# A change to a kernel

A Trainium2 kernel in raw Bass. Each change is traced through the code before it is run; then its result is given, and at the end why.

## The inputs

From the reference program:

~~~python
D_MODEL = 1024
BATCH = 1
SEQ = 2048
DEPTH = 1
DEC_BATCH = 1
DEC_SEQ = 64
PAST_LEN = 1024
CHUNK = 64
A_HEADS = 6
A_HEAD_DIM = 64
A_WIDTH = A_HEADS * A_HEAD_DIM
A_PAST_CHUNKS = 8
A_PAST_ROWS = A_PAST_CHUNKS * CHUNK
A_BAND = A_PAST_ROWS + CHUNK
A_REL_MIN = -(CHUNK - 1)
A_REL_MAX = 128
A_REL_SIZE = A_REL_MAX - A_REL_MIN + 1
ATT_SCALE = A_HEAD_DIM ** -0.5
B_HEADS = 6
B_HEAD_DIM = 64
B_WIDTH = B_HEADS * B_HEAD_DIM
B_GROUPS = 2
B_HPG = B_HEADS // B_GROUPS
B_STATE = 128
B_CONV = 4
B_CONV_DIM = B_WIDTH + 2 * B_GROUPS * B_STATE
SSD_CHUNK = 128
C_GROUPS = 4
C_GROUP_DIM = 64
C_WIDTH = C_GROUPS * C_GROUP_DIM
C_CHUNK = 128
D_MIX = A_WIDTH + B_WIDTH + C_WIDTH
IN_SIZES = (A_WIDTH, A_WIDTH, A_WIDTH, B_WIDTH, B_CONV_DIM, B_HEADS, C_WIDTH, C_WIDTH)
N_IN = 3 * A_WIDTH + B_WIDTH + B_CONV_DIM + B_HEADS + 2 * C_WIDTH
D_FF = 2816
FFN_CONV = 3
DN_ALPHA = (2 * DEPTH) ** 0.25
DN_BETA = (8 * DEPTH) ** -0.25
LN_EPS = 1e-5
RMS_EPS = 1e-5
~~~

The reference program's inputs, by name, type and shape:

~~~text
x_prompt: float32 [1, 2048, 1024]
x_sample: float32 [1, 64, 1024]
cache_attn_k: float32 [1, 1, 512, 6, 64]
cache_attn_v: float32 [1, 1, 512, 6, 64]
state_ssm: float32 [1, 1, 6, 64, 128]
state_ssm_conv: float32 [1, 1, 3, 896]
state_ffn_conv: float32 [1, 1, 2, 5632]
ln_in_g: float32 [1024]
ln_in_b: float32 [1024]
w_in: float32 [1, 1024, 2950]
attn_rel_bias: float32 [1, 6, 192]
ssm_conv_w: float32 [1, 4, 896]
ssm_conv_b: float32 [1, 896]
ssm_dt_bias: float32 [1, 6]
ssm_a_log: float32 [1, 6]
ssm_d: float32 [1, 6]
gmlp_w: float32 [1, 4, 128, 128]
gmlp_b: float32 [1, 4, 128]
mix_norm_g: float32 [1, 1024]
w_out: float32 [1, 1024, 1024]
ln1_g: float32 [1, 1024]
ln1_b: float32 [1, 1024]
ffn_w_in: float32 [1, 1024, 5632]
ffn_conv_w: float32 [1, 3, 5632]
ffn_conv_b: float32 [1, 5632]
ffn_w_out: float32 [1, 2816, 1024]
ln2_g: float32 [1, 1024]
ln2_b: float32 [1, 1024]
~~~

## The kernel

This version passes the check below. Parts that the changes do not touch are left out, as marked.

~~~python
import math
from contextlib import ExitStack
import concourse.bass as bass
from concourse import mybir
F32 = mybir.dt.float32
F32R = mybir.dt.float32r
ALU = mybir.AluOpType
ACT = mybir.ActivationFunctionType
P = 128
D = 1024
KD = D // P
SEQ = 2048
NSMP = 64
ROWS = SEQ + NSMP
NT = SEQ // P
CACHE = 512
HEADS = 6
HD = 64
AW = HEADS * HD
STATE = 128
XBC = AW + 4 * STATE
NXBC = XBC // P
CW = 256
CG = 4
DFF = 2816
# ... lines 26 to 30 left out
WIN = CACHE + P
# ... lines 32 to 36 left out
MO_AT = 102272
# ... lines 38 to 44 left out
def tile_rows(t):
    if isinstance(t, int):
        return slice(t * P, t * P + (NSMP if t == NT else P))
    return bass.ds(t * P, P)
def n_rows(t):
    return NSMP if isinstance(t, int) and t == NT else P
class Place:
    def __init__(self, nc, ctx, stage):
        self.nc, self.ctx, self.stage = nc, ctx, stage
    def sb(self, name, shape, dt=F32):
        return self.ctx.enter_context(self.nc.sbuf_tensor(f"{self.stage}_{name}", shape, dt))
    def here(self):
        return -(-self.nc.sbuf_base // 32) * 32
    def over(self, name, at, shape, dt=F32):
        return self.nc.alloc_sbuf_tensor_at(f"{self.stage}_{name}", shape, dt, offset=at)
    def ps(self, name, shape):
        return self.ctx.enter_context(self.nc.psum_tensor(f"{self.stage}_{name}", shape, F32))
    def sem(self, name):
        return self.nc.alloc_semaphore(f"{self.stage}_{name}")
def bc_row(ap1d, n):
    return ap1d.rearrange("(a n) -> a n", a=1).to_broadcast([P, n])
# ... lines 66 to 74 left out
def project_rows(nc, d):
    d["sbuf_base"] = nc.sbuf_base
    d["steps"] = {name: nc.alloc_sbuf_tensor(f"dt_{name}", [P, NT + 1, HEADS], F32)
                  for name in ("dt", "dta", "ncum", "ecum", "dts", "etot")}
    with nc.cleanup_on_exit(), ExitStack() as ctx:
        m = Place(nc, ctx, "pr")
        cols = [(V0, 512), (V0 + 512, 256), (G0, CW), (DT0, HEADS + CW)]
        at = [0, 512, 768, 1024]
        NW = 1024 + HEADS + CW
        raw_at = m.here()
        w_raw = m.sb("w_raw", [P, KD, NW])
# ... lines 86 to 99 left out
        ident = m.sb("ident", [P, P])
# ... lines 101 to 104 left out
        w_loaded = [m.sem(f"w_loaded{k}") for k in range(KD)]
# ... lines 106 to 117 left out
        next_loaded = [m.sem(f"next_loaded{k}") for k in range(4)]
# ... lines 119 to 122 left out
        def tiles(eng, step, then=None, before_last=None, behind_loop=None):
            step(0, 0, 0)
            step(1, 1, 0)
            if then:
                then()
            with eng.Fori(1, 7) as i:
                step(2 * i, 0, i)
                step(2 * i + 1, 1, i)
            if behind_loop:
                behind_loop()
            for t in (14, 15, 16):
                if t == NT and before_last:
                    before_last()
                step(t, t % 2, t // 2)
        with nc.Block() as block:
# ... lines 138 to 160 left out
                    sp.dma_start(d["z_rows"][tile_rows(t), :], z_out[:n, p, :]).then_inc(y_stored[p], 16)
                    sp.dma_start(d["uv_rows"][tile_rows(t), :], uv_out[:n, p, :]).then_inc(y_stored[p], 16)
# ... lines 163 to 168 left out
            def _(pool):
# ... lines 170 to 192 left out
                def load_next(k):
                    rows = slice(k * P, (k + 1) * P)
                    pool.dma_start(d["pf_w_raw"][:, k, 0:2 * AW], d["w_in"][rows, 0:2 * AW]).then_inc(next_loaded[k], 16)
                    pool.dma_start(d["pf_w_raw"][:, k, 2 * AW:], d["w_in"][rows, X0:X0 + XBC]).then_inc(next_loaded[k], 16)
# ... lines 197 to 360 left out
def project_features(nc, d):
    NC_, steps = NT + 1, d["steps"]
    with nc.cleanup_on_exit(), ExitStack() as ctx:
# ... lines 364 to 369 left out
        W = PFW
        dt, dta, ncum, ecum, dts, etot = (steps[name] for name in ("dt", "dta", "ncum", "ecum", "dts", "etot"))
        raw_at = m.here()
        assert raw_at == d["raw_at"]
        w_raw, w_raw_place = d["pf_w_raw"], m.sb("w_raw_place", [P, 4, W])
        xt, xt_place = d["pf_xt"], m.sb("xt_place", [P, 2, KD, GN])
        dt_bias, a_row = m.sb("dt_bias", [P, HEADS]), m.sb("a_row", [P, HEADS])
        bias = m.over("bias", raw_at, [P, HEADS, WIN])
# ... lines 378 to 383 left out
        d.update(at_q=at_q, at_k=at_k, at_v=at_v)
# ... lines 385 to 393 left out
        NV = 8 * NXBC
        ident, vec_rows, vecs = m.sb("ident", [P, P]), m.sb("vec_rows", [NV, P]), m.sb("vecs", [P, 8, NXBC])
# ... lines 396 to 399 left out
        w_loaded = [m.sem(f"w_loaded{k}") for k in range(4)]
# ... lines 401 to 405 left out
        chain_done, exp_done, dta_all_done, cum_done, ncum_done, decay_done = (m.sem("chain_done"), m.sem("exp_done"), m.sem("dta_all_done"),
                                                                              m.sem("cum_done"), m.sem("ncum_done"), m.sem("decay_done"))
# ... lines 408 to 421 left out
        def groups(eng, step, then=None):
# ... lines 423 to 446 left out
        def scale(j):
# ... lines 448 to 452 left out
        with nc.Block() as block:
# ... lines 454 to 597 left out
            def _(dve):
# ... lines 599 to 660 left out
                def time_steps():
# ... lines 662 to 680 left out
                    dve.memset(dta[NSMP:, NT, :], 0.0).then_inc(dta_all_done, 1)
                groups(dve, step, time_steps)
                dve.wait_ge(cum_done, 1)
# ... lines 684 to 686 left out
                dve.tensor_tensor(num[:], ncum[:], ps_y[:, 6, P:P + NC_ * HEADS].rearrange("p (t h) -> p t h", h=HEADS),
                                  ALU.add).then_inc(ncum_done, 1)
                dve.wait_ge(exp_done, 3)
# ... lines 690 to 692 left out
            def _(pe):
                def step(g, p, i):
# ... lines 695 to 704 left out
                    if first:
                        for k in range(KD):
# ... lines 707 to 711 left out
                            if k == 1:
                                pe.wait_ge(ident_done, 1)
                                pe.wait_ge(vec_loaded, 48)
                                pe.transpose(ps_y[:, 7, 0:NV], vec_rows[:], ident[0:NV, 0:NV]).then_inc(vec_turned, 1)
# ... lines 716 to 730 left out
                pe.matmul(ps_y[:, 6, P:P + NC_ * HEADS], ones[:], flat, start=True, stop=True).then_inc(cum_done, 1)
                pe.wait_ge(conv_done, NXBC * (NG + 1))
                for e, rows in enumerate((halo[:].rearrange("p a b -> p (a b)"), halo_smp.rearrange("p a b -> p (a b)"))):
                    last = pe.transpose(ps_y[0:3 * NXBC, 7, e * P:(e + 1) * P], rows, ident[:])
                last.then_inc(states_turned, 1)
class Band:
# ... lines 737 to 748 left out
        return (k if k < CACHE // P else NT) if self.smp else self.first() + k
    def key_blocks(self, k, n):
# ... lines 751 to 756 stand in the diff
        bias, bias_place = d["bias"], m.sb("bias_place", [P, HEADS, WIN])
        q, q_place = d["at_q"], m.sb("q_place", [P, 2, HEADS, P])
        kr, v_all, kv_place = d["at_k"], d["at_v"], m.sb("kv_place", [P, NT + 1, 5 * AW])
        v = v_all[:, :, 4 * AW:]
        q_smp = m.sb("q_smp", [P, HEADS, NSMP], F32R)
        cache = m.sb("cache", [P, 4, HEADS, 2, HD])
        ident, ident_r = m.sb("ident", [P, P]), m.sb("ident_r", [P, HD], F32R)
        s = m.sb("s", [P, 3, WIN])
        pt = m.sb("pt", [P, 2, 5, P])
# ... lines 766 to 771 stand in the diff
        zero_done, ident_done, ident_r_done = m.sem("zero_done"), m.sem("ident_done"), m.sem("ident_r_done")
        cache_loaded, cache_turned, cache_hi_done, cache_lo_done = (
            m.sem("cache_loaded"), m.sem("cache_turned"), m.sem("cache_hi_done"), m.sem("cache_lo_done"))
        loaded = [m.sem("loaded0"), m.sem("loaded1")]
        smp_loaded = m.sem("smp_loaded")
        s_done, biased, ntop_done, exp_done = m.sem("s_done"), m.sem("biased"), m.sem("ntop_done"), m.sem("exp_done")
# ... lines 778 to 786 stand in the diff
                step(Band(t - 1) if t else None, Band(t), Band(t + 1) if t < NT else None, t % 2)
            for t in range(LOOP0):
                straight(t)
            with eng.Fori(LOOP0 // 2, LOOP1 // 2) as i:
                for p in range(2):
                    t = 2 * i + p
                    step(Band(t - 1), Band(t), Band(t + 1), p)
            if before_last:
                before_last()
            for t in range(LOOP1, NT + 1):
                straight(t)
        def heads(eng, step, before_last=None):
# ... lines 799 to 804 left out
            tiles(eng, tile_step, before_last)
# ... lines 806 to 816 left out
        def col(t):
            return slice(t, t + 1) if isinstance(t, int) else bass.ds(t, 1)
        def keys(e, h, blk, n=P):
            at = 2 * AW * e + h * P
            return kr[:, blk, at:at + n]
        def load_keys(eng, b, p):
            done = smp_loaded if b.smp else loaded[p]
            cols, blk = tile_rows(b.t), col(b.t)
            for e, part in enumerate(("qk_hi", "qk_lo")):
                for at in (0, HD):
                    k_part = kr[at:at + HD, blk, 2 * AW * e:2 * AW * (e + 1)].rearrange("p a (h c) -> p (a h) c", c=P)[:, :, :b.nq]
                    eng.dma_start(k_part.bitcast(F32), by_head[part][:, HEADS:, cols]).then_inc(done, 16)
            eng.dma_start(v[:b.nq, blk, :], d["v_rows"][cols, :].rearrange("(a p) w -> p a w", a=1)).then_inc(done, 16)
        with nc.Block() as block:
            @block.sync
            def _(sp):
                def load(b, p):
                    load_queries(sp, b, p)
                    if not (isinstance(b.t, int) and b.t <= READY):
                        load_keys(sp, b, p)
                load_keys(sp, Band(READY), READY % 2)
                def step(before, cur, after, p):
                    if after is not None and not (isinstance(after.t, int) and after.t == 1):
                        wait_if(sp, s_done, HEADS * cur.t)
                        alone(sp) if not isinstance(cur.t, int) else None
                        load(after, 1 - p)
# ... lines 843 to 845 left out
                tiles(sp, step, load_cache_v)
# ... lines 847 to 853 stand in the diff
                def move_caches():
# ... lines 855 to 858 left out
                    pool.dma_start(d["prompt_v"], d["v_rows"][SEQ - 512:SEQ, :]).then_inc(caches_stored, 16)
                    pool.dma_start(d["sample_v"], d["v_rows"][SEQ:ROWS, :]).then_inc(caches_stored, 16)
                    pool.dma_start(d["sample_gmlp_v"], d["uv_rows"][SEQ:ROWS, CW:]).then_inc(caches_stored, 16)
                def store_o(b, p):
                    pool.wait_ge(o_done, HEADS * (b.t + 1))
                    alone(pool)
                    pool.dma_start(d["mixed"][tile_rows(b.t), 0:AW], o[:b.nq, p, :]).then_inc(o_stored[p], 16)
                def step(before, cur, after, p):
                    if before is not None:
# ... lines 868 to 878 stand in the diff
                dve.tensor_copy(ident_r[:], ident[:, 0:HD]).then_inc(ident_r_done, 1)
                def add_bias(x):
# ... lines 881 to 888 left out
                    dve.tensor_tensor_reduce(out=s[:b.nq, h % 3, :b.width], in0=ps_s[:b.nq, par, :b.width],
                                             in1=bias[:b.nq, h, b.col0:b.col0 + b.width], scale=1.0, scalar=-3e38,
                                             op0=ALU.add, op1=ALU.max, accum_out=top[:b.nq, h:h + 1]).then_inc(biased, 1)
# ... lines 892 to 894 left out
                def normalise(x):
                    b, p, h = x
                    n, par = HEADS * b.t + h, h % 2
                    if h == 0 and not (isinstance(b.t, int) and b.t < 2):
                        dve.wait_ge(o_stored[p], tile_count(b, p, 16))
# ... lines 900 to 935 left out
                for b in range(5):
                    n = P if b < 4 else NSMP
                    dve.wait_ge(rows_turned, b + 1)
                    src = ps_s[:n, b // 2, (b % 2) * 512:(b % 2) * 512 + AW] if b < 4 else ps_t[:n, 0:AW]
                    dve.tensor_copy(k_rows[:n, b, :], src).then_inc(rows_done, 1)
            @block.scalar
            def _(act):
                def exp(x):
# ... lines 944 to 946 left out
                    act.activation(s[:b.nq, h % 3, :b.width], s[:b.nq, h % 3, :b.width], ACT.Exp,
                                   bias=ntop[:b.nq, h:h + 1],
                                   accum_out=total[:b.nq, h:h + 1]).then_inc(exp_done, 1)
# ... lines 950 to 968 left out
            def _(pe):
                pe.wait_ge(ident_done, 1)
                def score(x):
                    b, p, h = x
                    n, par = HEADS * b.t + h, h % 2
                    if h == 0:
                        if b.smp:
                            pe.wait_ge(smp_loaded, 16 * 8)
                        elif not (isinstance(b.t, int) and b.t < 2):
                            pe.wait_ge(loaded[p], loads(b, p))
# ... lines 979 to 987 left out
                def turn(x):
                    b, p, h = x
                    n, par = HEADS * b.t + h, h % 2
                    pe.wait_ge(exp_done, n + 1)
                    wait_if(pe, pt_done, n)
                    for k in range(b.nb):
                        w = b.block_rows(k)
                        at = k * P if k < NFIRST else REST + (k - NFIRST) * P
# ... lines 996 to 1025 left out
                def turn_cache():
                    pe.wait_ge(cache_loaded, 16 * 8)
                    pe.wait_ge(o_done, HEADS * LOOP1 - 1)
                    for h in range(HEADS):
                        wait_if(pe, cache_lo_done, h - 1)
                        for k in range(CACHE // P):
                            twice = cache[:, k, h].rearrange("p a f -> p (a f)")
                            last = pe.transpose(ps_o[:, h % 2, k * P:(k + 1) * P], twice, ident[:])
                        last.then_inc(cache_turned, 1)
# ... lines 1035 to 1039 left out
                for b in range(5):
# ... lines 1041 to 1045 left out
                        pe.matmul(dst[:, c], keys(0, h, blk, n), ident_r[:], start=True, stop=False)
                        last = pe.matmul(dst[:, c], keys(1, h, blk, n), ident_r[:], start=False, stop=True)
# ... lines 1048 to 1056 stand in the diff
        at = MO_AT
        for name, shape, dt in (("w_raw", [P, KD, D], F32), ("w_hi", [P, KD, D], F32R), ("w_lo", [P, KD, D], F32R), ("mt_hi", [P, 2, KD, P], F32R),
                                ("mt_lo", [P, 2, KD, P], F32R), ("mx", [P, 2, D], F32), ("g_mix", [P, D], F32), ("ss", [P, 8], F32),
                                ("rms", [P, 8], F32), ("inv", [P, 8], F32)):
            mo[name] = m.over(f"mo_{name}", at, shape, dt)
            at += 4 * math.prod(shape[1:])
        mo_sq = m.over("mo_sq", MO_AT + 4 * D * (3 * KD - 1), [P, D])
# ... lines 1064 to 1077 stand in the diff
        y1, y2, y3 = m.sb("y1", [P, AW]), m.sb("y2", [P, AW]), m.sb("y3", [P, AW])
        ob, oc = m.sb("ob", [P, 2, AW]), m.sb("oc", [P, 2, CW])
# ... lines 1080 to 1086 stand in the diff
                                                                        m.sem("exp_done"), m.sem("cbm_done"), m.sem("mix_done"))
        scaled, off_done, st_done, diag_done, gm_done = m.sem("scaled"), m.sem("off_done"), m.sem("st_done"), m.sem("diag_done"), m.sem("gm_done")
        y1_done, y2_done, y3_done, ob_done, oc_done = m.sem("y1_done"), m.sem("y2_done"), m.sem("y3_done"), m.sem("ob_done"), m.sem("oc_done")
        decayed_done, state_done = m.sem("decayed_done"), m.sem("state_done")
        o_stored, fin_stored = mo["o_stored"], mo["fin_stored"]
        fin_turned, fin_done, init_turned = m.sem("fin_turned"), m.sem("fin_done"), m.sem("init_turned")
        assert m.here() <= MO_AT
        def chunks(eng, step, also=None):
# ... lines 1095 to 1100 left out
                    step(4 * i + b, b, b % 2, i)
            for t in range(12, NC_):
# ... lines 1103 to 1108 stand in the diff
            return a[:, col(t), :].rearrange("p a h -> p (a h)").unsqueeze(2).to_broadcast([P, HEADS, HD])
        def by_head(a):
            return a.rearrange("p (h c) -> p h c", h=HEADS)
# ... lines 1112 to 1129 stand in the diff
                    alone(sp)
                    sp.dma_start(d["mixed"][tile_rows(t), 2 * AW:], oc[:n, p, :]).then_inc(o_stored[p], 16)
# ... lines 1132 to 1149 stand in the diff
                pool.memset(ones[:], 1.0).then_inc(zero_done, 1)
                pool.wait_ge(zero_done, 2)
                pool.affine_select(out=upper[:], in_=ones[:], compare_op=ALU.is_ge, fill=0.0, base=0,
                                   pattern=[[1, P]], channel_multiplier=-1).then_inc(const_done, 1)
                def scale(t, p):
                    n = n_rows(t)
                    pool.wait_ge(rows_done, t + 1)
# ... lines 1157 to 1163 left out
                    pool.tensor_tensor(by_head(xd[:n, p, :]), x, d_row[:n, :].unsqueeze(2).to_broadcast([n, HEADS, HD]),
                                       ALU.mult).then_inc(scaled, 1)
                def back(t, b, p, i):
                    n = n_rows(t)
                    pool.wait_ge(state_done, NT + 2 if isinstance(t, int) and t == NT else t + 1)
                    pool.tensor_tensor(by_head(decayed[:]), by_head(state[:]), per_head(etot, t), ALU.mult).then_inc(decayed_done, 1)
                    pool.wait_ge(y1_done, t + 1)
                    wait_if(pool, y3_done, t)
                    pool.tensor_tensor(y2[:n, :], y1[:n, :], xd[:n, p, :], ALU.add).then_inc(y2_done, 1)
# ... lines 1173 to 1180 stand in the diff
                        scale(t + 1, 1 - p)
                    back(t, b, p, i)
                chunks(pool, step)
                pool.wait_ge(fin_done, 1)
                pool.dma_start(d["prompt_ssm"].rearrange("(m p) n -> p m n", p=P), st_out[:, 0]).then_inc(fin_stored, 16)
                pool.wait_ge(fin_done, 2)
# ... lines 1187 to 1192 stand in the diff
                    if not (isinstance(t, int) and t < 2):
# ... lines 1194 to 1209 stand in the diff
                        for s, (c, w) in enumerate(MIX_PARTS):
                            last = act.activation(mo_sq[:, c:c + w], mo["mx"][:, 0, c:c + w], ACT.Square, accum_out=mo["ss"][:, s:s + 1])
                        last.then_inc(mo["sq_done"], 1)
                def take_state(f):
                    act.wait_ge(fin_turned, f + 1)
                    act.copy(st_out[:, f], ps_st[:, 0:AW].rearrange("p (m n) -> p m n", m=3)).then_inc(fin_done, 1)
# ... lines 1216 to 1219 left out
                act.wait_ge(mo["m_turned"], 1)
                act.copy(mo["mt_hi"][:, 0], ps_a[:].rearrange("p (k c) -> p k c", k=KD)).then_inc(mo["m_hi_done"], 1)
                take_state(1)
            @block.vector
            def _(dve):
                dve.memset(state[:], 0.0).then_inc(state_done, 1)
                def gmlp_weights():
# ... lines 1227 to 1249 stand in the diff
                    n = n_rows(t)
                    dve.wait_ge(exp_done, t + 1)
                    dve.wait_ge(cbm_done, t + 1)
                    if not (isinstance(t, int) and t < 2):
                        dve.wait_ge(diag_done, t - 1)
                    for g in range(2):
# ... lines 1256 to 1273 stand in the diff
                    dve.wait_ge(decayed_done, t + 1)
                    dve.tensor_tensor(state[:], decayed[:], ps_st[:, 0:AW], ALU.add).then_inc(state_done, 1)
# ... lines 1276 to 1279 left out
                    wait_if(dve, ob_done, t)
                    dve.tensor_tensor(y3[:n, :], y2[:n, :], ps_diag[:n, 0:AW], ALU.add).then_inc(y3_done, 1)
                    dve.wait_ge(gm_done, t + 1)
                    if not (isinstance(t, int) and t < 2):
                        dve.wait_ge(o_stored[p], 32 * (2 * i + b // 2))
# ... lines 1285 to 1291 stand in the diff
                        dve.tensor_copy(state[:], ps_st[:, 0:AW]).then_inc(state_done, 1)
                def scale_next(t):
                    if t == NT:
                        dve.wait_ge(mo["sq_done"], 1)
                        dve.tensor_scalar(mo["ss"][:, 0:2], mo["ss"][:, 0:2], 1.0 / AW, EPS, ALU.mult, ALU.add)
                        dve.tensor_scalar(mo["ss"][:, 2:3], mo["ss"][:, 2:3], 1.0 / CW, EPS, ALU.mult, ALU.add).then_inc(mo["ms_done"], 1)
                        for k in range(MO_READY):
                            dve.wait_ge(mo["w_hi_done"], k + 1)
                            dve.tensor_tensor(mo["w_lo"][:, k, :], mo["w_raw"][:, k, :], mo["w_hi"][:, k, :].bitcast(F32),
# ... lines 1301 to 1310 left out
                dve.wait_ge(mo["m_hi_done"], 1)
                dve.tensor_tensor(mo["mt_lo"][:, 0], ps_a[:].rearrange("p (k c) -> p k c", k=KD), mo["mt_hi"][:, 0].bitcast(F32),
                                  ALU.subtract).then_inc(mo["m_lo_done"], 1)
            @block.tensor
# ... lines 1315 to 1330 stand in the diff
                    for h in range(HEADS):
                        last = pe.matmul(ps_a[:n, h * P:h * P + n], dta_t[:n, p, h:h + 1].to_broadcast([n, n]), upper[:n, :n],
                                         start=True, stop=True)
                    last.then_inc(cum_done, 1)
# ... lines 1335 to 1341 stand in the diff
                    n = n_rows(t)
# ... lines 1343 to 1352 left out
                    if isinstance(t, int) and t == 0:
# ... lines 1354 to 1360 stand in the diff
                    for h in range(HEADS):
# ... lines 1362 to 1364 left out
                    if more:
# ... lines 1366 to 1372 stand in the diff
                        pe.wait_ge(seg_done, NC_)
                        for k in range(KD):
                            last = pe.transpose(ps_a[:, k * P:(k + 1) * P], mo["mx"][:, 0, k * P:(k + 1) * P], ident[:])
                        last.then_inc(mo["m_turned"], 1)
                    if isinstance(t, int) and t == NT - 1:
                        turn_state(NT + 1)
                        pe.wait_ge(fin_done, 1)
                        for j in range(3):
                            last = pe.transpose(ps_st[:, j * P:(j + 1) * P], st_in[:, j, :], ident[:])
                        last.then_inc(init_turned, 1)
                def turn_state(value):
                    pe.wait_ge(state_done, value)
                    for j in range(3):
                        last = pe.transpose(ps_st[:, j * P:(j + 1) * P], state[:, j * P:(j + 1) * P], ident[:])
# ... lines 1387 to 1390 left out
def mix_out(nc, d):
    with nc.cleanup_on_exit(), ExitStack() as ctx:
        m = Place(nc, ctx, "mo")
        segs = MIX_PARTS
        mo = d["mo"]
        w_raw, w_hi, w_lo, mt_hi, mt_lo, mx, g_mix = (mo[name] for name in ("w_raw", "w_hi", "w_lo", "mt_hi", "mt_lo", "mx", "g_mix"))
# ... lines 1397 to 1401 left out
        ident = m.sb("ident", [P, P])
# ... lines 1403 to 1405 left out
        w_hi_done, w_lo_done, mx_loaded = mo["w_hi_done"], mo["w_lo_done"], mo["mx_loaded"]
        sq_done, ms_done, rms_done, inv_done, mx_done = (mo[name] for name in ("sq_done", "ms_done", "rms_done", "inv_done", "mx_done"))
        m_turned, m_hi_done, m_lo_done = mo["m_turned"], mo["m_hi_done"], mo["m_lo_done"]
# ... lines 1409 to 1415 left out
        def tiles(eng, step):
            step(0, 0, 0)
            step(1, 1, 0)
            with eng.Fori(1, 7) as i:
                step(2 * i, 0, i)
                step(2 * i + 1, 1, i)
            for t in (14, 15, 16):
                step(t, t % 2, t // 2)
# ... lines 1424 to 1427 left out
        with nc.Block() as block:
            @block.sync
            def _(sp):
                def load_mx(t, p):
                    n = n_rows(t)
                    if not early(t):
                        sp.wait_ge(m_turned, t - 1)
                    alone(sp) if not early(t) else None
                    sp.dma_start(mx[:n, p, :], d["mixed"][tile_rows(t), :]).then_inc(mx_loaded[p], 16)
                def load_x(t, p):
# ... lines 1438 to 1441 left out
                    sp.dma_start(x[:n, p, :], d["x_rows"][tile_rows(t), :]).then_inc(x_loaded[p], 16)
# ... lines 1443 to 1517 left out
            def _(dve):
                def scale(t, p):
# ... lines 1520 to 1620 left out
def ffn_up(nc, d):
    fd = {name: nc.alloc_semaphore(f"fd_{name}") for name in ("w_hi_done", "w_lo_done", "h_hi_done", "h_lo_done", "states_stored")}
    fd.update({name: [nc.alloc_semaphore(f"fd_{name}{i}") for i in range(n)] for name, n in (("w_loaded", 4), ("h_loaded", 4), ("h_stored", 2))})
    d["fd"] = fd
    with nc.cleanup_on_exit(), ExitStack() as ctx:
# ... lines 1626 to 1634 left out
        GAP = H + LASTP
# ... lines 1636 to 1647 left out
        fd.update(raw=fd_raw, h_raw=fd_h_raw, h_hi=fd_h_hi, h_lo=fd_h_lo, w=fd_w)
        x_hi, x_lo = m.sb("x_hi", [P, 7, KH, WX], F32R), m.sb("x_lo", [P, 7, KH, WX], F32R)
        w_raw = m.sb("w_raw", [P, 2, 2, KD, P])
# ... lines 1651 to 1659 left out
        ident = m.sb("ident", [P, P])
# ... lines 1661 to 1663 left out
        ps_a, ps_b, ps_c, ps_v = m.ps("ps_a", [P, 2, 512]), m.ps("ps_b", [P, 2, 512]), m.ps("ps_c", [P, 2, 512]), m.ps("ps_v", [P, 512])
# ... lines 1665 to 1671 left out
        w_loaded = [{i: m.sem(f"w_loaded{p}_{i}") for i in range(W_S2, W_S4 + 1)} for p in range(2)]
# ... lines 1673 to 1710 left out
        with nc.Block() as block:
            @block.sync
            def _(sp):
                def load_half(j, p, half, done):
                    at = j * P + half * DFF
# ... lines 1716 to 1813 left out
            def differences(eng, q):
                n = H + width(q)
                b11, b21, b12, b22 = (xb[:, s, :, :n] for s in (X_B11, X_B21, X_T1, X_B22))
                t1, t2, t3, t4 = (xb[:, s, :, :n] for s in (X_T1, X_T2, X_T3, X_T4))
                def t3_step():
                    eng.wait_ge(xb_loaded[0], loaded_x(q)[0])
                    eng.wait_ge(xb_loaded[1], loaded_x(q)[0])
                    eng.wait_ge(rest_loaded, loaded_x(q)[1])
                    eng.wait_ge(xb_zeroed, 2 if q == NQ - 1 else 1)
                    if q:
                        eng.wait_ge(x_lo_done, 7 * q)
                    eng.tensor_tensor(t3, b22, b12, ALU.subtract).then_inc(t_done, 1)
                def t1_step():
                    eng.wait_ge(t_done, 4 * q + 1)
                    eng.tensor_tensor(t1, b12, b11, ALU.subtract).then_inc(t_done, 1)
                def t2_step():
                    eng.wait_ge(t_done, 4 * q + 2)
                    eng.tensor_tensor(t2, b22, t1, ALU.subtract).then_inc(t_done, 1)
                def t4_step():
                    eng.wait_ge(t_done, 4 * q + 3)
                    eng.tensor_tensor(t4, b21, t2, ALU.subtract).then_inc(t_done, 1)
                return t3_step, t1_step, t2_step, t4_step
# ... lines 1836 to 1845 left out
            def _(act):
# ... lines 1847 to 1965 left out
                def keep_states(src, mt):
                    for e in range(2):
                        at = GAP - 2 + e
# ... lines 1969 to 2164 left out
def ffn_down(nc, d):
    with nc.cleanup_on_exit(), ExitStack() as ctx:
# ... lines 2167 to 2177 left out
        w_loaded, h_loaded, vec_loaded = fd["w_loaded"], fd["h_loaded"], m.sem("vec_loaded")
# ... lines 2179 to 2185 left out
        def tiles(eng, step):
            step(2, 0, 1)
            step(3, 1, 1)
            with eng.Fori(2, NT // 2) as i:
                step(2 * i, 0, i)
                step(2 * i + 1, 1, i)
            step(NT, 0, NT // 2)
# ... lines 2193 to 2378 left out
OUTPUTS = [
# ... lines 2380 to 2387 left out
SCRATCH = [
# ... lines 2389 to 2394 left out
def build(nc):
    d = {name: nc.dram_tensor(name, shape, F32, kind="ExternalInput").ap() for name, shape in INPUTS}
    d.update({name: nc.dram_tensor(name, shape, F32, kind="ExternalOutput").ap() for name, shape, _ in OUTPUTS})
    d.update({name: nc.dram_tensor(name, shape, dt, kind="Internal").ap() for name, shape, dt in SCRATCH})
# ... lines 2399 to 2410 left out
~~~

## The check

Each version is built for the chip and then run in the instruction-level simulator with its race detector on. The run must end, and the outputs must be finite and agree with the reference within bounds. A version can fail by a data race, a semaphore race, a deadlock, NaN or inf, wrong values, a read of memory that it has not written, or a refusal by the build. The simulator fills memory that was never written with NaN and refuses most reads of bytes that still belong to an earlier tile. The race detector takes semaphore waits and drains, with what follows from them, as order. Queue order serves between TensorE's matmuls and transposes, except in the row-tile case below; on another engine it does not order a compute instruction's write after an earlier compute instruction's read, whatever the distance. It also counts as data races, when nothing orders them, two engines on one PSUM bank and 32-partition quadrant, reads included; two matmuls from different row tiles of one tiling mode into one bank and quadrant; and two Pool instructions in which different Q7 cores both read or both write the same 16 partitions, the cores being counted from each operand's start partition. A wait on an engine's compute instruction covers its earlier compute instructions. Most reads of SBUF or PSUM bytes last written under another tensor's name are refused, padding included.

## Change 1, to the kernel above

~~~diff
--- before.py
+++ after.py
@@ -751,6 +751,9 @@
         at = (k if k < CACHE // P else NT) if self.smp else self.first() + k
         return slice(at, at + n) if isinstance(at, int) else bass.ds(at, n)
 def attention(nc, d):
+    sg = {"o_stored": [nc.alloc_semaphore("at_o_stored0"), nc.alloc_semaphore("at_o_stored1")],
+          "rows_stored": nc.alloc_semaphore("at_rows_stored"), "caches_stored": nc.alloc_semaphore("at_caches_stored")}
+    d["sg"] = sg
     with nc.cleanup_on_exit(), ExitStack() as ctx:
         m = Place(nc, ctx, "at")
         assert m.here() == d["bias_at"]
@@ -766,6 +769,10 @@
         top, ntop, total, inv = (m.sb("top", [P, HEADS]), m.sb("ntop", [P, HEADS]), m.sb("total", [P, HEADS]), m.sb("inv", [P, HEADS]))
         o = m.sb("o", [P, 2, AW])
         k_rows = m.sb("k_rows", [P, 5, AW])
+        at = m.here()
+        for name, shape in (("xbc", [P, 2, NXBC, P]), ("z", [P, 2, AW]), ("uv", [P, 2, 2 * CW]), ("ws", [P, CG, P]), ("gb", [P, 8]),
+                            ("d_row", [P, 8]), ("st_in", [P, 3, P])):
+            sg[name] = m.sb(f"sg_{name}", shape)
         ps_s, ps_t, ps_o = m.ps("ps_s", [P, 2, 1024]), m.ps("ps_t", [P, 1024]), m.ps("ps_o", [P, 2, 512])
         NFIRST, REST = 3, 512
         NO_REST = HEADS * NFIRST
@@ -778,9 +785,8 @@
         turned, pt_done = m.sem("turned"), m.sem("pt_done")
         rest_turned, rest_done = m.sem("rest_turned"), m.sem("rest_done")
         pv_done, inv_done, o_done = m.sem("pv_done"), m.sem("inv_done"), m.sem("o_done")
-        o_stored = [m.sem("o_stored0"), m.sem("o_stored1")]
-        rows_turned, rows_done, rows_stored = m.sem("rows_turned"), m.sem("rows_done"), m.sem("rows_stored")
-        caches_stored = m.sem("caches_stored")
+        o_stored, rows_stored, caches_stored = sg["o_stored"], sg["rows_stored"], sg["caches_stored"]
+        rows_turned, rows_done, next_loaded = m.sem("rows_turned"), m.sem("rows_done"), m.sem("next_loaded")
         LOOP0, LOOP1 = 6, 14
         def tiles(eng, step, before_last=None):
             def straight(t):
@@ -847,7 +853,6 @@
                 sp.wait_ge(rows_done, 5)
                 sp.dma_start(d["prompt_k"].rearrange("(b p) w -> p b w", p=P), k_rows[:, 0:4, :]).then_inc(rows_stored, 16)
                 sp.dma_start(d["sample_k"], k_rows[:NSMP, 4, :]).then_inc(rows_stored, 16)
-                sp.wait_ge(rows_stored, 32)
             @block.gpsimd
             def _(pool):
                 make_identity(pool, ident, zero_done, ident_done)
@@ -868,11 +873,18 @@
                         store_o(before, 1 - p)
                     if isinstance(cur.t, int) and cur.t == LOOP0 - 1:
                         move_caches()
-                tiles(pool, step)
+                def load_next():
+                    pool.dma_start(sg["d_row"][:, 0:HEADS], bc_row(d["ssm_d"], HEADS)).then_inc(next_loaded, 16)
+                    pool.dma_start(sg["ws"][:], d["gmlp_w"].rearrange("g i j -> i g j")).then_inc(next_loaded, 16)
+                    pool.dma_start(sg["gb"][:, 0:CG], d["gmlp_b"].rearrange("g i -> i g"), allow_slow_non_contiguous=True).then_inc(next_loaded, 16)
+                    pool.dma_start(sg["st_in"][:], d["state_ssm"].rearrange("(m p) n -> p m n", p=P)).then_inc(next_loaded, 16)
+                    for t in range(2):
+                        pool.dma_start(sg["xbc"][:, t], d["xbc_t"][:, :, tile_rows(t)]).then_inc(next_loaded, 16)
+                        pool.dma_start(sg["z"][:, t, :], d["z_rows"][tile_rows(t), :]).then_inc(next_loaded, 16)
+                        pool.dma_start(sg["uv"][:, t, :], d["uv_rows"][tile_rows(t), :]).then_inc(next_loaded, 16)
+                tiles(pool, step, load_next)
                 store_o(Band(NT), 0)
-                pool.wait_ge(o_stored[0], 16 * 9)
-                pool.wait_ge(o_stored[1], 16 * 8)
-                pool.wait_ge(caches_stored, 48)
+                pool.wait_ge(next_loaded, 16 * 10)
             @block.vector
             def _(dve):
                 dve.wait_ge(ident_done, 1)
@@ -1048,9 +1060,9 @@
                     last.then_inc(rows_turned, 1)
 def ssd_and_gmlp(nc, d):
     names = ("w_hi_done", "w_lo_done", "g_mix_loaded", "sq_done", "ms_done", "rms_done", "inv_done", "mx_done",
-             "m_turned", "m_hi_done", "m_lo_done", "fin_stored")
+             "m_turned", "m_hi_done", "m_lo_done", "fin_stored", "w_loaded")
     mo = {name: nc.alloc_semaphore(f"mo_{name}") for name in names}
-    mo.update({name: [nc.alloc_semaphore(f"mo_{name}{i}") for i in range(n)] for name, n in (("w_loaded", KD), ("mx_loaded", 2), ("o_stored", 2))})
+    mo.update({name: [nc.alloc_semaphore(f"mo_{name}{i}") for i in range(n)] for name, n in (("mx_loaded", 2), ("o_stored", 2))})
     d["mo"] = mo
     with nc.cleanup_on_exit(), ExitStack() as ctx:
         m = Place(nc, ctx, "sg")
@@ -1064,14 +1076,15 @@
         NC_ = NT + 1
         ident, upper, ones = m.sb("ident", [P, P]), m.sb("upper", [P, P]), m.sb("ones", [P, P])
         dt, dta, ncum, ecum, dts, etot = (d["steps"][name] for name in ("dt", "dta", "ncum", "ecum", "dts", "etot"))
-        d_row = m.sb("d_row", [P, HEADS])
-        ws, wt, gb = m.sb("ws", [P, CG, P]), m.sb("wt", [P, CG, P]), m.sb("gb", [P, CG])
-        st_in, st_out = m.sb("st_in", [P, 3, P]), m.sb("st_out", [P, 2, 3, P])
+        head = d["sg"]
+        d_row, ws, gb, st_in = (head[name] for name in ("d_row", "ws", "gb", "st_in"))
+        d_row = d_row[:, 0:HEADS]
+        wt, st_out = m.sb("wt", [P, CG, P]), m.sb("st_out", [P, 2, 3, P])
         state = m.sb("state", [P, AW])
         decayed = m.sb("decayed", [P, AW])
-        xbc = m.sb("xbc", [P, 4, NXBC, P])
-        z, uv = m.sb("z", [P, 4, AW]), m.sb("uv", [P, 4, 2 * CW])
-        dta_t, ncum_t = m.sb("dta_t", [P, 2, HEADS]), m.sb("ncum_t", [P, 2, HEADS])
+        xbc_slots = m.sb("xbc", [P, 4, NXBC, P])
+        z_slots, uv_slots = m.sb("z", [P, 4, AW]), m.sb("uv", [P, 4, 2 * CW])
+        dta_t, cum_t = m.sb("dta_t", [P, 2, HEADS]), m.sb("cum_t", [P, 2, HEADS])
         rows = m.sb("rows", [P, 2, AW + 2 * STATE])
         xdt, xds, xd = m.sb("xdt", [P, 2, AW]), m.sb("xds", [P, 2, AW]), m.sb("xd", [P, 2, AW])
         seg, cbm, mix = m.sb("seg", [P, 2, HEADS, P]), m.sb("cbm", [P, 2, 2, P]), m.sb("mix", [P, 2, HEADS, P])
@@ -1080,7 +1093,7 @@
         ps_a, ps_r = m.ps("ps_a", [P, 1024]), m.ps("ps_r", [P, 1024])
         ps_c, ps_off, ps_diag, ps_st = m.ps("ps_c", [P, 512]), m.ps("ps_off", [P, 512]), m.ps("ps_diag", [P, 512]), m.ps("ps_st", [P, 512])
         zero_done, ident_done, const_done = m.sem("zero_done"), m.sem("ident_done"), m.sem("const_done")
-        small_loaded, wt_turned, wt_done = m.sem("small_loaded"), m.sem("wt_turned"), m.sem("wt_done")
+        wt_turned, wt_done = m.sem("wt_turned"), m.sem("wt_done")
         loaded = [m.sem(f"loaded{b}") for b in range(4)]
         dta_done, cum_done, rows_turned, cb_done = m.sem("dta_done"), m.sem("cum_done"), m.sem("rows_turned"), m.sem("cb_done")
         rows_done, seg_done, exp_done, cbm_done, mix_done = (m.sem("rows_done"), m.sem("seg_done"),
@@ -1103,6 +1116,12 @@
                 if also:
                     also(t)
                 step(t, t % 4, t % 2, t // 4)
+        def in_place(t):
+            return isinstance(t, int) and t < 2
+        def slot(name, t, b):
+            if in_place(t):
+                return head[name][:, t]
+            return {"xbc": xbc_slots, "z": z_slots, "uv": uv_slots}[name][:, b]
         def col(t):
             return slice(t, t + 1) if isinstance(t, int) else bass.ds(t, 1)
         def per_head(a, t):
@@ -1112,18 +1131,13 @@
         with nc.Block() as block:
             @block.sync
             def _(sp):
-                sp.dma_start(d_row[:], bc_row(d["ssm_d"], HEADS)).then_inc(small_loaded, 16)
-                sp.dma_start(ws[:], d["gmlp_w"].rearrange("g i j -> i g j")).then_inc(small_loaded, 16)
                 def load(t, b):
                     n = n_rows(t)
-                    sp.dma_start(xbc[:, b, :, :n], d["xbc_t"][:, :, tile_rows(t)]).then_inc(loaded[b], 16)
-                    sp.dma_start(z[:n, b, :], d["z_rows"][tile_rows(t), :]).then_inc(loaded[b], 16)
-                    sp.dma_start(uv[:n, b, :], d["uv_rows"][tile_rows(t), :]).then_inc(loaded[b], 16)
-                load(0, 0)
-                sp.dma_start(gb[:], d["gmlp_b"].rearrange("g i -> i g"), allow_slow_non_contiguous=True).then_inc(small_loaded, 16)
-                sp.dma_start(st_in[:], d["state_ssm"].rearrange("(m p) n -> p m n", p=P)).then_inc(small_loaded, 16)
-                for t in range(1, 4):
-                    load(t, t)
+                    sp.dma_start(xbc_slots[:, b, :, :n], d["xbc_t"][:, :, tile_rows(t)]).then_inc(loaded[b], 16)
+                    sp.dma_start(z_slots[:n, b, :], d["z_rows"][tile_rows(t), :]).then_inc(loaded[b], 16)
+                    sp.dma_start(uv_slots[:n, b, :], d["uv_rows"][tile_rows(t), :]).then_inc(loaded[b], 16)
+                for t in range(2, 6):
+                    load(t, t % 4)
                 def step(t, b, p, i):
                     n = n_rows(t)
                     sp.wait_ge(oc_done, t + 1)
@@ -1132,18 +1146,24 @@
                     sp.wait_ge(ob_done, t + 1)
                     alone(sp)
                     sp.dma_start(d["mixed"][tile_rows(t), AW:2 * AW], ob[:n, p, :]).then_inc(o_stored[p], 16)
-                    if not isinstance(t, int) or t + 4 <= NT:
+                    if not isinstance(t, int) or 2 <= t and t + 4 <= NT:
                         load(t + 4, b)
+                    if not isinstance(t, int):
+                        k = bass.ds(t - 4, 1)
+                        sp.dma_start(mo["w_raw"][:, k, :], d["w_out"][bass.ds((t - 4) * P, P), :].rearrange(
+                            "(a p) c -> p a c", a=1)).then_inc(mo["w_loaded"], 16)
                 def load_next(t):
                     if t == 4:
-                        for k in range(KD):
-                            sp.dma_start(mo["w_raw"][:, k, :], d["w_out"][k * P:(k + 1) * P, :]).then_inc(mo["w_loaded"][k], 16)
                         sp.dma_start(mo["g_mix"][:], bc_row(d["mix_norm_g"], D)).then_inc(mo["g_mix_loaded"], 16)
                     if t == 12:
                         for p in range(2):
                             sp.wait_ge(o_stored[p], 32)
                             sp.dma_start(mo["mx"][:, p, :], d["mixed"][tile_rows(p), :]).then_inc(mo["mx_loaded"][p], 16)
                 chunks(sp, step, load_next)
+                sp.wait_ge(head["o_stored"][0], 16 * 9)
+                sp.wait_ge(head["o_stored"][1], 16 * 8)
+                sp.wait_ge(head["rows_stored"], 32)
+                sp.wait_ge(head["caches_stored"], 48)
             @block.gpsimd
             def _(pool):
                 make_identity(pool, ident, zero_done, ident_done)
@@ -1173,8 +1193,7 @@
                     pool.wait_ge(y3_done, t + 1)
                     if not (isinstance(t, int) and t < 2):
                         pool.wait_ge(o_stored[p], 32 * (2 * i + b // 2))
-                    pool.tensor_tensor(ob[:n, p, :], y3[:n, :], z[:n, b, :], ALU.mult).then_inc(ob_done, 1)
-                pool.wait_ge(small_loaded, 64)
+                    pool.tensor_tensor(ob[:n, p, :], y3[:n, :], slot("z", t, b)[:n], ALU.mult).then_inc(ob_done, 1)
                 scale(0, 0)
                 def step(t, b, p, i):
                     if not isinstance(t, int) or t + 1 <= NT:
@@ -1187,6 +1206,12 @@
                 pool.dma_start(d["sample_ssm"].rearrange("(m p) n -> p m n", p=P), st_out[:, 1]).then_inc(fin_stored, 16)
             @block.scalar
             def _(act):
+                def take_dta(t, p):
+                    if not (isinstance(t, int) and t < 2):
+                        act.wait_ge(cum_done, t - 1)
+                        act.wait_ge(seg_done, t - 1)
+                    act.activation(cum_t[:, p, :], ncum[:, col(t), :].rearrange("p a h -> p (a h)"), ACT.Copy, scale=-1.0)
+                    act.copy(dta_t[:, p, :], dta[:, col(t), :].rearrange("p a h -> p (a h)")).then_inc(dta_done, 1)
                 def front(t, p):
                     n = n_rows(t)
                     act.wait_ge(rows_turned, t + 1)
@@ -1194,16 +1219,27 @@
                         act.wait_ge(scaled, t - 1)
                         act.wait_ge(st_done, t - 1)
                     act.copy(rows[:n, p, :], ps_r[:n, 0:AW + 2 * STATE]).then_inc(rows_done, 1)
+                    act.wait_ge(cum_done, t + 1)
+                    act.wait_ge(dta_done, t + 1)
+                    if not (isinstance(t, int) and t < 2):
+                        act.wait_ge(mix_done, t - 1)
+                    for h in range(HEADS):
+                        last = act.activation(seg[:n, p, h, :n], ps_a[:n, h * P:h * P + n], ACT.Relu, bias=cum_t[:n, p, h:h + 1], scale=-1.0)
+                    last.then_inc(seg_done, 1)
                     act.wait_ge(seg_done, t + 1)
-                    act.activation(seg[:n, p, :, :n], seg[:n, p, :, :n], ACT.Exp).then_inc(exp_done, 1)
+                    act.activation(seg[:n, p, :, :n], seg[:n, p, :, :n], ACT.Exp, scale=-1.0).then_inc(exp_done, 1)
+                take_dta(0, 0)
+                take_dta(1, 1)
                 front(0, 0)
                 def step(t, b, p, i):
+                    if not isinstance(t, int) or t + 2 <= NT:
+                        take_dta(t + 2, p)
                     if not isinstance(t, int) or t + 1 <= NT:
                         front(t + 1, 1 - p)
                 def split_next(t):
                     if 12 <= t < NT:
+                        act.wait_ge(mo["w_loaded"], 16 * KD)
                         for k in (2 * (t - 12), 2 * (t - 12) + 1):
-                            act.wait_ge(mo["w_loaded"][k], 16)
                             act.copy(mo["w_hi"][:, k, :], mo["w_raw"][:, k, :]).then_inc(mo["w_hi_done"], 1)
                     if t == NT - 1:
                         act.wait_ge(mo["mx_loaded"][0], 16)
@@ -1227,23 +1263,11 @@
                     dve.wait_ge(wt_turned, 1)
                     dve.tensor_tensor(wt[:], ps_off[:].rearrange("p (g j) -> p g j", g=CG),
                                       upper[:].unsqueeze(1).to_broadcast([P, CG, P]), ALU.mult).then_inc(wt_done, 1)
-                def take_dta(t, p):
-                    if not (isinstance(t, int) and t < 2):
-                        dve.wait_ge(cum_done, t - 1)
-                        dve.wait_ge(seg_done, t - 1)
-                    dve.tensor_copy(ncum_t[:, p, :], ncum[:, col(t), :].rearrange("p a h -> p (a h)"))
-                    dve.tensor_copy(dta_t[:, p, :], dta[:, col(t), :].rearrange("p a h -> p (a h)")).then_inc(dta_done, 1)
-                def differences(t, p):
-                    n = n_rows(t)
-                    dve.wait_ge(cum_done, t + 1)
-                    dve.wait_ge(dta_done, t + 1)
+                def causal(t, p):
+                    n = n_rows(t)
+                    dve.wait_ge(cb_done, t + 1)
                     if not (isinstance(t, int) and t < 2):
                         dve.wait_ge(mix_done, t - 1)
-                    for h in range(HEADS):
-                        last = dve.tensor_scalar(seg[:n, p, h, :n], ps_a[:n, h * P:h * P + n], ncum_t[:n, p, h:h + 1], 0.0,
-                                                 ALU.add, ALU.min)
-                    last.then_inc(seg_done, 1)
-                    dve.wait_ge(cb_done, t + 1)
                     dve.tensor_tensor(cbm[:n, p, :, :n], ps_c[:n, 0:2 * P].rearrange("p (g l) -> p g l", g=2)[:, :, :n],
                                       upper[:n, :n].unsqueeze(1).to_broadcast([n, 2, n]), ALU.mult).then_inc(cbm_done, 1)
                 def mixing(t, p):
@@ -1256,18 +1280,14 @@
                         last = dve.tensor_tensor(mix[:n, p, 3 * g:3 * g + 3, :n], seg[:n, p, 3 * g:3 * g + 3, :n],
                                                  cbm[:n, p, g, :n].unsqueeze(1).to_broadcast([n, 3, n]), ALU.mult)
                     last.then_inc(mix_done, 1)
-                take_dta(0, 0)
-                take_dta(1, 1)
                 gmlp_weights()
-                differences(0, 0)
+                causal(0, 0)
                 mixing(0, 0)
                 def step(t, b, p, i):
                     n = n_rows(t)
                     more = not isinstance(t, int) or t + 1 <= NT
-                    if not isinstance(t, int) or t + 2 <= NT:
-                        take_dta(t + 2, p)
                     if more:
-                        differences(t + 1, 1 - p)
+                        causal(t + 1, 1 - p)
                     dve.wait_ge(off_done, t + 1)
                     wait_if(dve, y2_done, t)
                     dve.tensor_tensor(by_head(y1[:n, :]), by_head(ps_off[:n, 0:AW]), per_head(ecum, t)[:n], ALU.mult).then_inc(y1_done, 1)
@@ -1285,7 +1305,7 @@
                     for g in range(CG):
                         c = slice(g * 64, g * 64 + 64)
                         last = dve.scalar_tensor_tensor(out=oc[:n, p, c], in0=ps_c[:n, 2 * P + g * 64:2 * P + g * 64 + 64],
-                                                        scalar=gb[:n, g:g + 1], in1=uv[:n, b, c], op0=ALU.add, op1=ALU.mult)
+                                                        scalar=gb[:n, g:g + 1], in1=slot("uv", t, b)[:n, c], op0=ALU.add, op1=ALU.mult)
                     last.then_inc(oc_done, 1)
                     if isinstance(t, int) and t == NT - 1:
                         dve.wait_ge(init_turned, 1)
@@ -1315,16 +1335,17 @@
             def _(pe):
                 pe.wait_ge(const_done, 1)
                 pe.wait_ge(ident_done, 1)
-                pe.wait_ge(small_loaded, 64)
                 for g in range(CG):
                     last = pe.transpose(ps_off[:, g * P:(g + 1) * P], ws[:, g, :], ident[:])
                 last.then_inc(wt_turned, 1)
                 def front(t, b, p, i):
                     n = n_rows(t)
-                    pe.wait_ge(loaded[b], 48 * (i + 1))
+                    if not in_place(t):
+                        pe.wait_ge(loaded[b], 48 * (i + 1) - (48 if b < 2 else 0))
+                    xbc = slot("xbc", t, b)
                     wait_if(pe, rows_done, t)
                     for j in range(5):
-                        last = pe.transpose(ps_r[:n, j * P:(j + 1) * P], xbc[:, b, j, :n], ident[:])
+                        last = pe.transpose(ps_r[:n, j * P:(j + 1) * P], xbc[:, j, :n], ident[:])
                     last.then_inc(rows_turned, 1)
                     pe.wait_ge(dta_done, t + 1)
                     wait_if(pe, seg_done, t)
@@ -1335,7 +1356,7 @@
                     wait_if(pe, cbm_done, t)
                     wait_if(pe, oc_done, t - 1)
                     for g in range(2):
-                        last = pe.matmul(ps_c[:n, g * P:g * P + n], xbc[:, b, 3 + g, :n], xbc[:, b, 5 + g, :n], start=True, stop=True)
+                        last = pe.matmul(ps_c[:n, g * P:g * P + n], xbc[:, 3 + g, :n], xbc[:, 5 + g, :n], start=True, stop=True)
                     last.then_inc(cb_done, 1)
                 front(0, 0, 0, 0)
                 def step(t, b, p, i):
@@ -1354,7 +1375,7 @@
                         pe.wait_ge(wt_done, 1)
                     for g in range(2):
                         c = slice(3 * g * HD, 3 * (g + 1) * HD)
-                        last = pe.matmul(ps_off[:n, c], xbc[:, b, 5 + g, :n], state[:, c], start=True, stop=True)
+                        last = pe.matmul(ps_off[:n, c], slot("xbc", t, b)[:, 5 + g, :n], state[:, c], start=True, stop=True)
                     last.then_inc(off_done, 1)
                     pe.wait_ge(mix_done, t + 1)
                     wait_if(pe, y3_done, t)
@@ -1366,7 +1387,7 @@
                         pe.wait_ge(cbm_done, t + 2)
                     for g in range(CG):
                         last = pe.matmul(ps_c[:n, 2 * P + g * 64:2 * P + g * 64 + 64], wt[:n, g, :n],
-                                         uv[:n, b, CW + g * 64:CW + (g + 1) * 64], start=True, stop=True)
+                                         slot("uv", t, b)[:n, CW + g * 64:CW + (g + 1) * 64], start=True, stop=True)
                     last.then_inc(gm_done, 1)
                     if isinstance(t, int) and t == NT:
                         pe.wait_ge(mo["mx_done"], 1)
~~~

### Trace

1. The hunks, in order.
- Attention head: `at_o_stored0/1`, `at_rows_stored` and `at_caches_stored` now outlive the stage.
- Attention buffers: seven `sg_*` tensors are added after `k_rows`.
- Semaphores are rebound, and `next_loaded` is new.
- SP loses `wait_ge(rows_stored, 32)`.
- Pool gains `load_next` (10 DMAs) and loses its waits on `o_stored` (144, 128) and `caches_stored` (48).
- SSD: `w_loaded` becomes one semaphore. `d_row`, `ws`, `gb`, `st_in` and chunks 0 and 1 come from `head`. `ncum_t` becomes `cum_t`. `slot` and `in_place` are added.
- SSD SP: first loads are chunks 2 to 5, `w_raw` is loaded in the loop, and the store waits sit at the very end.
- Pool and PE drop `small_loaded`. ACT takes over `take_dta` and the differences; DVE keeps `causal`.

2. Prefetch count. `load_next` issues 4 + 2·3 = 10 DMAs of 16, and the Pool waits for 160 before the block ends. Only the full count is waited for, so which DMA adds what does not matter. `gb[:, 0:CG]` and `d_row[:, 0:HEADS]` are the only columns read later, so the padding stays unread.

3. Slot counts in SSD. Chunk 2: b=2, i=0, needs 48, one load. Chunk 4: b=0, i=1, needs 96−48 = 48, its first load. Chunk 8: 144−48 = 96. Chunk 16: 240−48 = 192, after loads 4, 8, 12 and 16. SP issues `load(t + 4, b)` for t = 2 to 12, which gives 6 to 16. The counts close.

4. `w_raw` in the loop: t = 4 to 11 gives k = 0 to 7, eight increments of 16. ACT waits for `16 * KD` = 128 at t = 12, the full total, so sharing the semaphore is harmless.

5. Arithmetic. The old value is min(a + ncum, 0). The new one is Relu(−a + cum) with cum = −ncum, then Exp with scale −1, which is exp(min(a + ncum, 0)). Same value.

6. ACT order. `take_dta(t+2)` waits `cum_done` t+1 and `seg_done` t+1, covering PE's read of `dta_t` and ACT's own read of `cum_t` for chunk t. `front` waits `dta_done`, then `mix_done` t−1 before rewriting `seg`, and `seg_done` t+1 before the in-place Exp. PE waits `seg_done` before rewriting `ps_a`. First trip: ACT does take_dta(0), take_dta(1), front(0); PE needs only `dta_done` ≥ 1. No cycle appears. `causal` waits `cb_done` and `mix_done`, which covers `cbm`.

7. Does the `mx` load at t = 12 read `mixed` rows whose attention columns are still in flight? `normalise` waits `o_stored[p]` from chunk 2 on, so the stores of tiles 0 and 1 were met inside attention. This closes.

8. Where do the attention buffers lie? With B the stage base: bias 15360, q 6144, kv 130560, q_smp 1536, cache 12288, ident 512, ident_r 256, s 7680, pt 5120, four small ones at 32 each. So `o` starts at B+179584, `k_rows` at B+182656 and the head at B+190336, with 7168+3072+4096+2048+32+32+1536 = 17984 bytes, ending at B+208320. B contains the six step tensors, 6·416 = 2496, plus whatever the builder reserves first. The SSD assert bounds the old sum: B + 80576 ≤ 102272, so B ≤ 21696. The new head fits in 229376 if B ≤ 21056.

9. The mo layout is fixed: w_raw 102272, w_hi 135040, w_lo 167808, mt_hi 200576, mt_lo 208768, mx 216960, g_mix 225152, end 229344. `mo_sq` is 196480 to 200576. The attention tail therefore lies under mo buffers for every possible B.

10. Which reads of that tail are open when SSD runs? Both stores from `k_rows`. Their waits were removed from attention, and now come after `chunks(sp, ...)`, the last thing SP does. The Trainium skill (DMA page) says the completion semaphore is the ordering available; leaving a block does not supply it for SP's `k_rows` stores.

11. First placement: the 16 KiB descriptor scratch sits at the bottom, since mo reaches 229344. With that reserve alone, B = 18880. `o` slot 0 is 198464 to 200000, inside `mo_sq`. ACT writes `mo_sq` at t = 15 after `mx_loaded[0]`, which SP raises without having waited `head["o_stored"]`. `k_rows` at 201536 also meets `mt_hi[:, 0]`, written by ACT after `m_turned`.

12. Same placement, head at 209216: ws 223552, gb 225600, d_row 225632, st_in 225664 to 227200. `g_mix` is 225152 to 229248, and SP loads it at t = 4 after chunk 3's `oc_done` and `ob_done`. Pool reads `d_row` in `scale` for chunks up to 16 and DVE reads `gb` every chunk; nothing orders these with the DMA. `mx` likewise covers `z` and `uv` of the head, but those chunks are done.

13. Second placement: no reserve, B = 2496. `o` is 182080 to 185152, `k_rows` to 192832, in rows 3 to 6 of `w_lo`. DVE writes `w_lo` rows below `MO_READY` at t = 16, before SP's final waits. `MO_READY` is not printed. The head is 192832 to 210816, with `gb` at 209216, inside `mt_lo[:, 0]` (208768 to 212864). DVE's last `gb` read increments `oc_done` 17; its later `mt_lo` write waits `m_hi_done`, which follows `m_turned`. PE raises that after `gm_done`, `mx_done` and `seg_done`, not after `oc_done`. DVE queue order does not order a write after a read. Lines 1301 to 1310 are left out, so a further wait there cannot be excluded.

14. Using `m.sb` tensors after their context closes differs from the `over` plus `_place` idiom. The Trainium skill does not say whether the builder minds; nothing rests on it.

15. Weighing. The counts, arithmetic and PSUM order hold. The faults are byte overlaps between the attention tail and mo. With the bottom reserve, the `g_mix` DMA over live `gb` and `d_row` is met first; it could also surface as a read of another tensor's bytes, but the unordered write and read come with it. Without the reserve, `mt_lo` over `gb` remains. The forecast is a data race.

Verdict before the run: it fails with a data race (chance of passing: 14 in 100).

### Result

The version failed with a data race.

~~~text
RaceCondition: Single-core race (core 0)
WRITE(sg_mo_g_mix_8566) without proper synchronization with prior op READ(at_sg_d_row) which is Pool instruction #154, but this WRITE is only synchronized with Pool instructions through #151. The current op is SDMA packets on HWDGE queue of SP (qSPDynamicHW) engines 0,1,2,3,4,5,6,7,8,9,10,11,12,13,14,15 (#409 on engine 0).
Prior Instruction I-8966 :  PL TensorTensor out=[dt.float32@sg_xd_set+384:[[768, 128], [1, 384]]] in=[dt.float32@sg_rows_set+640:[[1280, 128], [1, 384]], dt.float32@at_sg_d_row_set:[[8, 128], [1, 6], [0, 64]]] op=AluOpType.mult  update:S[sg_scaled]++1
Current Instruction I-8616 :  SP DMACopy out=[dt.float32@sg_mo_g_mix_8566_set:[[1024, 128], [1, 1024]]] in=[dt.float32@mix_norm_g_set:[[0, 128], [1, 1024]]] queue=qSPDynamicHW mode=Copy oob_is_err=True cce_op=AluOpType.bypass single_packet=False ant_dge_precooked=True  update:S[mo_g_mix_loaded]+=16
~~~

## Trying a fix

Step 12 found it: `sg_mo_g_mix`'s SP DMA I-8616 overwrites `at_sg_d_row`, read by Pool #154; the write is ordered only through #151. Reordering the head shelters live values in `mt_lo[:, 1]`. Step 13 adds `gb`; step 11's stores may need waits before `mx_loaded[0]`.

~~~diff
--- before.py
+++ after.py
@@ -771,6 +771,6 @@
         k_rows = m.sb("k_rows", [P, 5, AW])
         at = m.here()
-        for name, shape in (("xbc", [P, 2, NXBC, P]), ("z", [P, 2, AW]), ("uv", [P, 2, 2 * CW]), ("ws", [P, CG, P]), ("gb", [P, 8]),
-                            ("d_row", [P, 8]), ("st_in", [P, 3, P])):
+        for name, shape in (("uv", [P, 2, 2 * CW]), ("gb", [P, 8]), ("d_row", [P, 8]), ("st_in", [P, 3, P]), ("ws", [P, CG, P]),
+                            ("xbc", [P, 2, NXBC, P]), ("z", [P, 2, AW])):
             sg[name] = m.sb(f"sg_{name}", shape)
         ps_s, ps_t, ps_o = m.ps("ps_s", [P, 2, 1024]), m.ps("ps_t", [P, 1024]), m.ps("ps_o", [P, 2, 512])
@@ -1157,11 +1157,11 @@
                         sp.dma_start(mo["g_mix"][:], bc_row(d["mix_norm_g"], D)).then_inc(mo["g_mix_loaded"], 16)
                     if t == 12:
+                        sp.wait_ge(head["o_stored"][0], 16 * 9)
+                        sp.wait_ge(head["o_stored"][1], 16 * 8)
+                        sp.wait_ge(head["rows_stored"], 32)
                         for p in range(2):
                             sp.wait_ge(o_stored[p], 32)
                             sp.dma_start(mo["mx"][:, p, :], d["mixed"][tile_rows(p), :]).then_inc(mo["mx_loaded"][p], 16)
                 chunks(sp, step, load_next)
-                sp.wait_ge(head["o_stored"][0], 16 * 9)
-                sp.wait_ge(head["o_stored"][1], 16 * 8)
-                sp.wait_ge(head["rows_stored"], 32)
                 sp.wait_ge(head["caches_stored"], 48)
             @block.gpsimd
~~~

With B = 18880, `gb`, `d_row` and `st_in` occupy 213312 to 214912, inside `mt_lo[:, 1]`, which no printed SSD line writes. `g_mix` then meets only `z` of chunks 0 and 1, already met through `ob_done`. The earlier waits reach ACT through `mx_loaded[0]` and DVE through `sq_done`. The total and semaphore counts stay the same. A different base or an unprinted use of `mt_lo` remains the main risk. Chance of passing: 80 in 100.

The patched version passed the check.

The run confirms that the reported collision is gone; the patched version was not run on a chip. The new head order cures it and keeps the prefetch. The run does not prove "need waits" for the `o` and `k_rows` stores, whose moved waits went in with the new head order. "Step 13 adds `gb`" is false: step 12 already names it.

## Why change 1 failed

The deciding rule comes from the message and the check: two accesses to the same bytes, at least one of them a write, need an order, and between the Pool's read and SP's DMA only semaphore waits supply it here. Before the change, `d_row`, `gb`, `ws` and `st_in` were allocated in the SSD stage, below `assert m.here() <= MO_AT`, so no fixed `mo` buffer could lie over them.

A chip would be harmed (not run): `scale` of later chunks would multiply by norm weights once the DMA has landed.

The trace in hindsight. Step 12 decided it, with the bytes right for B = 18880. It is false in one phrase, "nothing orders these with the DMA": `ob_done` of chunk 3 orders `scale` for chunks 0 to 4, since the Pool runs `scale(t + 1, 1 - p)` before `back(t, b, p, i)`, and `oc_done` orders `gb` for chunks 0 to 3. Only later reads are open. It also gave `st_in` at 225664 without noting PE's read at `NT - 1`. The message rules out step 13's B = 2496: the named pair needs B above 18376. No run reported the late `o` and `k_rows` stores of steps 10 and 11, and the patched version moved their waits together with the other cure.

To carry over. When a prefetch keeps buffers of one stage alive into the next, compute their byte ranges against every fixed-offset buffer of that next stage, and compare their last reads with the waits before each write over them, whether a DMA or an engine makes it.
